# A change to a kernel

A Trainium2 kernel in raw Bass. Each change is traced through the code before it is run; then its result is given, and at the end why.

## The inputs

From the reference program:

~~~python
D_MODEL = 1024
BATCH = 1
SEQ = 256
DEPTH = 1
DEC_BATCH = 8
DEC_SEQ = 1
PAST_LEN = 1024
PAGE_SIZE = 128
H_A = 8
DH_A = 64
Q_BLOCK = 128
FORGET_BIAS = 7.0
H_B = 4
DK_B = 64
DV_B = 128
GLA_RANK = 16
GLA_TAU = 16.0
GLA_CHUNK = 64
N_EXPERTS = 32
TOP_K = 4
D_FF = 1024
SWIGLU_LIMIT = 7.0
SWIGLU_ALPHA = 1.702
MOE_BLOCK = 128
RMS_EPS = 1e-6
W_A = H_A * DH_A
WK_B = H_B * DK_B
WV_B = H_B * DV_B
IN_SIZES = (W_A, W_A, W_A, H_A, WK_B, WK_B, WV_B, WV_B, GLA_RANK, D_MODEL, D_MODEL)
D_IN = sum(IN_SIZES)
kernel_name = "fox_gla_parallel_moe_adaln_step"
_drawn_inputs = setup_inputs
def setup_inputs(seed: int = 0) -> dict:
    key = jax.random.key(seed)
    ks = jax.random.split(key, 40)
    n_pages = PAST_LEN // PAGE_SIZE
    n_phys = (DEC_BATCH * n_pages * 5) // 4
    f32 = jnp.float32
    def nrm(k, shape, scale):
        return jax.random.normal(k, shape, f32) * scale
    L = DEPTH
    d = D_MODEL
    inputs = {
        "x_prompt": nrm(ks[0], (BATCH, SEQ, d), 1.0),
        "x_sample": nrm(ks[1], (DEC_BATCH, DEC_SEQ, d), 1.0),
        "c_prompt": nrm(ks[2], (BATCH, d), 1.0),
        "c_sample": nrm(ks[3], (DEC_BATCH, d), 1.0),
        "cache_k": nrm(ks[4], (L, n_phys, PAGE_SIZE, H_A, DH_A), 1.0),
        "cache_v": nrm(ks[5], (L, n_phys, PAGE_SIZE, H_A, DH_A), 1.0),
        "cache_logf": jax.nn.log_sigmoid(FORGET_BIAS + nrm(ks[6], (L, n_phys, PAGE_SIZE, H_A), 1.0)),
        "state_gla": nrm(ks[7], (L, DEC_BATCH, H_B, DK_B, DV_B), 0.5),
        "page_table": jax.random.permutation(ks[8], n_phys)[:DEC_BATCH * n_pages]
                          .reshape(DEC_BATCH, n_pages).astype(jnp.int32),
        "g_mix": 1.0 + nrm(ks[9], (L, d), 0.01),
        "g_ffn": 1.0 + nrm(ks[10], (L, d), 0.01),
        "g_final": 1.0 + nrm(ks[11], (d,), 0.01),
        "w_ada": nrm(ks[12], (L, d, 6 * d), 0.5 * d ** -0.5),
        "b_ada": nrm(ks[13], (L, 6 * d), 0.01),
        "w_in": nrm(ks[14], (L, d, D_IN), d ** -0.5),
        "b_f": FORGET_BIAS + nrm(ks[15], (L, H_A), 0.5),
        "w_alpha": nrm(ks[16], (L, GLA_RANK, WK_B), GLA_RANK ** -0.5),
        "b_alpha": nrm(ks[17], (L, WK_B), 0.5),
        "g_gla": 1.0 + nrm(ks[18], (L, WV_B), 0.01),
        "w_branch": nrm(ks[19], (L, W_A + WV_B, d), W_A ** -0.5),
        "w_o": nrm(ks[20], (L, d, d), d ** -0.5),
        "w_router": nrm(ks[21], (L, d, N_EXPERTS), d ** -0.5),
        "b_router": nrm(ks[22], (L, N_EXPERTS), 0.01),
        "w_gu": nrm(ks[23], (L, N_EXPERTS, d, 2 * D_FF), d ** -0.5),
        "b_gu": nrm(ks[24], (L, N_EXPERTS, 2 * D_FF), 0.01),
        "w_d": nrm(ks[25], (L, N_EXPERTS, D_FF, d), D_FF ** -0.5),
        "b_d": nrm(ks[26], (L, N_EXPERTS, d), 0.01),
    }
    return inputs
def setup_inputs(seed=0):
    import zlib
    import numpy as np
    out = dict(_drawn_inputs(seed))
    spreads = {}
    factors = {'cache_k': 6.706,
     'cache_v': 5.467,
     'cache_logf': 200.0,
     'g_mix': 3.969,
     'g_ffn': 13.88,
     'g_final': 187.055,
     'g_gla': 30.05,
     'b_router': 24.821,
     'b_gu': 100.561,
     'b_d': 200.0}
    for name, (base, spread) in spreads.items():
        noise = np.random.default_rng([zlib.crc32(name.encode()), seed]).standard_normal(out[name].shape)
        drawn = base * np.exp(spread * noise) if base else spread * noise
        out[name] = __import__('jax').numpy.asarray(drawn.astype(out[name].dtype))
    for name, factor in factors.items():
        out[name] = (out[name] * factor).astype(out[name].dtype)
    return out
~~~

## The kernel

This version passes the check below. Parts that the changes do not touch are left out, as marked.

~~~python
from contextlib import ExitStack
import concourse.bass as bass
import numpy as np
from concourse import mybir
F32 = mybir.dt.float32
I32 = mybir.dt.int32
U32 = mybir.dt.uint32
ALU = mybir.AluOpType
ACT = mybir.ActivationFunctionType
AX_X = mybir.AxisListType.X
P = 128
D = 1024
KT = D // P
TP = 256
NS = 8
T = TP + NS
HA, DH = 8, 64
WA = HA * DH
HB, DK, DV = 4, 64, 128
CH = 64
NCH = TP // CH
PAGES, PAGE, N_PHYS = 8, 128, 80
NE, TOPK, FF = 32, 4, 1024
# ... lines 24 to 30 left out
EPS = 1e-6
# ... lines 32 to 39 left out
TOK_TILES = [(0, 128), (128, 128), (256, 8)]
# ... lines 41 to 45 left out
WIN = {"qa": (QA, 512), "ka": (KA, 512), "va": (VA, 512), "fqk": (QB, 512), "vb": (VB, 512),
# ... lines 47 to 49 left out
SLOT = 512 * KT
# ... lines 51 to 57 left out
VEC_ROWS = {"b_ada": (0, 48), "g_mix": (48, 8), "g_ffn": (56, 8), "g_final": (64, 8), "g_gla": (72, 4),
# ... lines 59 to 61 left out
def decoder_step(nc, x_prompt, x_sample, c_prompt, c_sample, cache_k, cache_v, cache_logf, state_gla,
# ... lines 63 to 66 left out
    with ExitStack() as ctx:
# ... lines 68 to 71 left out
        ps = ctx.enter_context(nc.psum_tensor("ps", [P, 8, 512], F32))
        ring = sb("ring", [P, SLOTS, SLOT])
        early = sb("early", [P, 2 * D + SLOT])
        zone = sb("zone", [P, 8656 + SLOT])
        spare_1024 = sb("spare_1024", [P, FF])
        ident = sb("ident", [P, P])
        ones = sb("ones", [P, P])
        before = sb("before", [P, P])
        after = sb("after", [P, P])
# ... lines 81 to 92 left out
        v_tok = sb("v_tok", [P, 2, WA])
        oT = sb("oT", [P, 4, T])
        attn = sb("attn", [P, 4, 384])
        gla_S = sb("gla_S", [P, NCH, 2, DV])
        f_tok = sb("f_tok", [P, 5, HA])
        dec_scores = sb("dec_scores", [P, HA * NS, PAGES])
        small = sb("small", [P, N_SMALL])
        rows_512 = sb("rows_512", [P, 512])
        def part(base, rows, off, *dims):
            n = int(np.prod(dims))
            ap = base[rows, off:off + n]
            if len(dims) == 2:
                return ap.rearrange("p (a b) -> p a b", b=dims[1])
            if len(dims) == 3:
                return ap.rearrange("p (a b c) -> p a b c", b=dims[1], c=dims[2])
            return ap
        def feature_columns(k):
            return slice((k // 2) * 2 * P + k % 2, (k // 2 + 1) * 2 * P, 2)
        ALLP = slice(0, P)
# ... lines 112 to 126 left out
        rbT = part(zone, ALLP, 5280, 4, T)
# ... lines 128 to 142 left out
        moving = part(zone, ALLP, 9424, HB, TP)
# ... lines 144 to 148 left out
        fT = part(attn_flat, slice(0, HA), 384, T)
        f_nabs = part(attn_flat, slice(0, HA), 648, T)
        alrT = part(attn_flat, slice(32, 48), 912, T)
        masked = rows_512[:, :]
        kd_tok = tok[:, 0, 0:512].rearrange("p (i c k) -> p i c k", i=2, c=NCH)
        stack = tok[:, 1:3, :].rearrange("p a b -> p (a b)").rearrange("p (c h v) -> p c h v", c=NCH, h=HB)
        c_rows = hT[0:9, :, :].rearrange("p a b -> p (a b)")[:, 0:D]
        junk = hT[:, :, :].rearrange("p a b -> p (a b)")[:, D + 64:2 * D + 64]
# ... lines 157 to 164 stand in the diff
        xg = part(zone, ALLP, 2112, KT, 4, CAP)
        gate_hid = part(zone, ALLP, 4160, 2 * FF)
        hid = part(zone, ALLP, 5184, FF)
        first_gate, first_sig = part(zone, ALLP, 4160, FF), spare_1024
        sig_ps = ps[:, 0:2, :].rearrange("p a b -> p (a b)")
        up_ps = ps[:, 2:4, :].rearrange("p a b -> p (a b)")
        b_gu_rows = part(zone, ALLP, 6208, 512)
        pick = part(zone, ALLP, 6720, 2, 4, PCAP)
        put = part(zone, ALLP, 7168, 3, 4, CAP)
        putT = part(zone, ALLP, 7936, 2, T)
        place = part(zone, ALLP, 8464, 3, NE)
        gates = part(zone, ALLP, 8560, 3, NE)
# ... lines 177 to 184 left out
        spare = {6: [[(gate_hid, 0, 2 * FF)], [(ye_tok[0], 0, FF), (ye_tok[1], FF, FF)]],
                 7: [[(zone, 0, 2 * FF)], [(oT_flat, 0, FF), (spare_1024, FF, FF)]]}
        def columns_in(homes, c):
            for home, c0, width in homes:
                if c0 <= c * 512 < c0 + width:
                    return home[:, c * 512 - c0:(c + 1) * 512 - c0]
        expert_row = dec_scores[:, :, :].rearrange("p a b -> p (a b)")[:, 0:4 * CAP].rearrange("p (e c) -> p e c", c=CAP)
        sample_acc = dec_scores[:, :, :].rearrange("p a b -> p (a b)")[:, 4 * CAP:4 * CAP + KT * NS].rearrange("p (k c) -> p k c", c=NS)
        at = [0]
        def tiny(rows, *dims):
            off = at[0]
            at[0] += int(np.prod(dims))
            assert at[0] <= N_SMALL, at[0]
# ... lines 198 to 203 stand in the diff
        qb_new = tiny(P, 2, NS, 2)
        s_new = tiny(P, HA, NS)
        f_diag = tiny(NS, HA, NS)
# ... lines 207 to 212 stand in the diff
        o_new = tiny(P, 4, NS)
        o_past = tiny(P, 4, NS)
        assert at[0] >= 512
        small_early = small[:, 0:512]
# ... lines 217 to 252 left out
        vector_full, vector_free = sem("vector_full"), sem("vector_free")
# ... lines 254 to 260 left out
        def sig(name):
            if name not in named:
                named[name] = sem("s_" + name)
            return named[name]
        v_index, a_index, q_index = {}, {}, {}
# ... lines 266 to 296 left out
        def load_pages(eng, item, half, done, slot_free):
            slot = landing[item][0]
            rows = (cache_k if item[0] == "K" else cache_v)[0].rearrange("n s h d -> n s (h d)")
# ... lines 300 to 303 left out
            for j, page in zip(order, pages):
                eng.dma_start(ring[:, slot, j * WA:(j + 1) * WA],
                              rows[bass.ds(page, 1), :, :].rearrange("a s c -> (a s) c")).then_inc(done, 16)
        block = ctx.enter_context(nc.Block())
        @block.tensor
        def _(pe):
            def vector_bank(ahead=0):
                n = len(v_index) + ahead
                if n >= 3:
                    pe.wait_ge(vector_free, n - 2)
                return ps[:, 2 + n % 3, :]
            def vector_filled(ins, name):
                ins.then_inc(vector_full, 1)
                v_index[name] = len(v_index) + 1
# ... lines 318 to 325 left out
            def from_vector(name):
                pe.wait_ge(vector_free, v_index[name])
            def from_scalar(name):
                pe.wait_ge(scalar_free, a_index[name])
# ... lines 330 to 334 left out
            def transpose(out, in_):
                n = in_.shape[0]
                return pe.transpose(out, in_, ident[0:n, 0:n])
            pe.wait_ge(sig("ones"), 1)
# ... lines 339 to 411 left out
            def project(item, col, width, name, last=False, free=True, halfway=None):
                w = slot_ap(item)[:, 0:WIN[item][1] * KT].rearrange("p (k c) -> p k c", k=KT)
                c0 = col - WIN[item][0]
# ... lines 415 to 470 left out
            for k in range(KT):
                pe.matmul(bank[0:HA, 0:T], w_f[:, k, :], hT[:, k, :], start=(k == 0), stop=(k == KT - 1),
                          skip_group_check=True)
                ins = pe.matmul(bank[32:48, 0:T], w_alr[:, k, :], hT[:, k, :], start=(k == 0), stop=(k == KT - 1),
                                skip_group_check=True)
# ... lines 476 to 543 left out
            def pair_scores(i):
                banks = [vector_bank(), vector_bank(ahead=1)]
                last = [None, None]
                for t in range(2):
                    c0, n = (0, P) if t == 0 else (P, 2 * P)
                    for f in range(2):
                        half = slice(64 * f, 64 * f + 64)
                        pe.matmul(banks[f][:, c0:c0 + n], qT[half, i, t * P:(t + 1) * P], kT[half, i, 0:n],
                                  start=True, stop=False)
                    for f in range(2):
                        half, row = slice(64 * f, 64 * f + 64), 64 * f + 2 * i + f
                        last[f] = pe.matmul(banks[f][:, c0:c0 + n], ident[half, row:row + 1].to_broadcast([64, P]),
                                            neg_cum[half, 0:n], start=False, stop=True)
                for f in range(2):
                    vector_filled(last[f], f"scores{2 * i + f}")
            def head_turn(h):
                pe.wait_ge(sig("probs"), h + 1)
                bank = scalar_bank()
# ... lines 562 to 583 stand in the diff
                if m == 0:
                    arrived(pe, item)
                project(item, WIN[item][0] + m * P, P, f"{item}_{m}", last=(m == 3))
            def cached_values(i):
                item, group = f"V{i}", i // 4
                arrived(pe, item)
                pe.wait_ge(*second_half_landed(item))
                v = slot_ap(item)[:, 0:PAGES * WA].rearrange("p (j c) -> p j c", j=PAGES)
                for n in range(PAGES):
                    b, j = page_of(item, n)
                    row = 32 * (b % 4)
                    ins = pe.matmul(ps[row:row + HA, 5 + group, :], dec_scores[:, b:HA * NS:NS, j], v[:, n, :],
                                    start=(j == 0), stop=(j == PAGES - 1), skip_group_check=True)
                release(ins, item)
# ... lines 598 to 606 left out
            for s in range(11):
                if s == 6:
                    cached_values(1)
                if s < HA and s % 2 == 0:
                    pair_scores(s // 2)
                if s == 1:
                    pe.wait_ge(sig("dec_max"), 1)
                    bank = vector_bank()
                    vector_filled(transpose(bank[0:64, 0:P], dec_max), "dec_maxT")
                if s == 3:
                    pe.wait_ge(sig("dec_diag"), 1)
                    bank = vector_bank()
# ... lines 619 to 627 stand in the diff
                elif s in (1, 3, 4):
# ... lines 629 to 641 stand in the diff
                for c in (2 * c2, 2 * c2 + 1):
                    for h in range(HB):
                        i, other = h // 2, 64 - 64 * (h % 2)
                        c0 = (c % 2) * 256 + i * DV
                        ins = pe.matmul(bank[other:other + 64, c0:c0 + DV], vbT[:, h, c * CH:(c + 1) * CH],
# ... lines 647 to 650 left out
            for i in range(2):
                banks, last = [vector_bank(), vector_bank(ahead=1)], [None, None]
                for c in range(NCH):
                    for f in range(2):
                        half, other = slice(64 * f, 64 * f + 64), slice(64 - 64 * f, 128 - 64 * f)
# ... lines 656 to 661 left out
            for i in range(2):
                for c in range(NCH):
                    for f in range(2):
                        half, other = slice(64 * f, 64 * f + 64), slice(64 - 64 * f, 128 - 64 * f)
                        c0 = (i * NCH + c) * 64
# ... lines 667 to 672 left out
            from_scalar("kd_tok1")
            for i in range(2):
                banks, last = [vector_bank(), vector_bank(ahead=1)], [None, None]
                for c in range(NCH):
                    for f in range(2):
                        half, other = slice(64 * f, 64 * f + 64), slice(64 - 64 * f, 128 - 64 * f)
                        last[f] = pe.matmul(banks[f][half, c * DV:(c + 1) * DV], kd_tok[other, i, c, :],
                                            stack[other, c, 2 * i + f, :], start=True, stop=True)
                for f in range(2):
                    vector_filled(last[f], f"kv{i}{f}")
# ... lines 683 to 702 stand in the diff
            pe.wait_ge(sig("values_cleared"), 2)
            state = slot_ap("state")[:, 0:NS * 2 * DV].rearrange("p (b i v) -> p b i v", b=NS, i=2)
            for b4 in range(2):
                for i in range(2):
                    for g in range(4):
                        c0 = (2 * b4 + i) * DV
                        ins = pe.matmul(ps[32 * g:32 * g + 2, 5, c0:c0 + DV], qb_new[:, i, 4 * b4 + g, :],
                                        state[:, 4 * b4 + g, i, :], start=True, stop=True, skip_group_check=True)
# ... lines 711 to 727 stand in the diff
            modulate(8, ps[:, 7, :], [0])
            gate_tile()
            modulate(8, ps[:, 7, :], [1, 2])
            gate_tile()
            modulate(8, ps[:, 7, :], [3])
            wb = [slot_ap(f"wb{n}")[:, 0:4096].rearrange("p (k c) -> p k c", k=4) for n in range(2)]
            def branch_tile(n, m):
                bank = vector_bank()
                for k in range(4):
                    ins = pe.matmul(bank[:, 0:T], wb[n][:, k, m * P:(m + 1) * P], (oT[:, :, :], obT)[n][:, k, :],
                                    start=(k == 0), stop=(k == 3))
                vector_filled(ins, f"y{n}_{m}")
# ... lines 740 to 743 left out
            for m in range(KT):
# ... lines 745 to 747 left out
                if m == 4:
                    pe.wait_ge(sig("w_r"), 32)
                    from_vector("modT2")
                    bank = vector_bank()
                    for k in range(KT):
                        rows = slice(NE * (k % 4), NE * (k % 4) + NE)
                        ins = pe.matmul(bank[rows, 0:9], w_r[:, k, :], modT[:, 24 + k, 0:9],
                                        start=(k < 4), stop=(k >= 4), skip_group_check=True)
                    vector_filled(ins, "shift_parts")
                if m == 5:
                    from_vector("shift_parts")
                    bank = vector_bank()
                    pe.matmul(bank[:, 0:NE], shift_parts[:, 0:1].to_broadcast([P, P]), row_in_32, start=True, stop=True)
# ... lines 761 to 767 stand in the diff
            wo = [slot_ap(f"wo{n}")[:, 0:4096].rearrange("p (k c) -> p k c", k=KT) for n in range(2)]
            pe.wait_ge(sig("wr_gain"), 1)
            pe.wait_ge(sig("sums_cleared"), 1)
            def raw_logits(numbers):
                pe.wait_ge(sig("x1"), numbers[-1] + 1)
                for k in numbers:
                    rows = slice(NE * (k % 4), NE * (k % 4) + NE)
                    pe.matmul(ps[rows, 5, 0:TP], wr_gain[:, k, :], xT[:, k, 0:TP],
                              start=(k < 4), stop=(k >= 4), skip_group_check=True)
                pe.wait_ge(sig("xs_gain"), numbers[-1] + 1)
                for k in numbers:
                    rows = slice(NE * (k % 4), NE * (k % 4) + NE)
# ... lines 780 to 821 left out
            def gate_bias(par, banks):
                for c in banks:
                    for j in range(2):
                        rows = slice(NE * c, NE * c + NE)
                        pe.matmul(ps[64 * j:64 * j + CAP, c, :], expert_row[rows, 2 * par + j, :],
                                  b_gu_rows[rows, :], start=True, stop=False,
                                  skip_group_check=True)
            pe.wait_ge(sig("rows_ready"), 1)
            pe.wait_ge(sig("b_gu_rows"), 64)
            pe.wait_ge(vector_free, len(v_index))
# ... lines 832 to 898 left out
            def gate_up(q, par, edge, cold, gone, half_by_half=False, between=None, by_tile=False, in_halves=False, units=False):
# ... lines 900 to 905 left out
                for k in range(KT):
# ... lines 907 to 921 left out
                    for c in order:
                        for j in range(2):
                            cols = slice(c * 512, (c + 1) * 512)
                            if in_spare:
                                rows = columns_in(spare[k][j], c)
                            elif units and (j, k) in unit:
                                rows = columns_in(unit[j, k], c)
                            else:
                                rows = w[:, j, cols] if by_tile else w_two[j][:, k % 2, cols]
# ... lines 931 to 942 left out
            def turn_last_hidden(rnd, q, n):
# ... lines 944 to 949 left out
                for k in range(2):
                    c0 = (n // 2) * 2 * P + k * P
# ... lines 952 to 1136 left out
        def _(act):
# ... lines 1138 to 1144 left out
            for name, (r0, n) in VEC_ROWS.items():
# ... lines 1146 to 1148 left out
                src = row(vectors[name], n // 2, 2 * P) if name != "g_final" else g_final.rearrange("(r p) -> r p", p=2 * P)
# ... lines 1150 to 1154 left out
            def take(name):
                act.wait_ge(scalar_full, a_index[name])
                return ps[:, (a_index[name] - 1) % 2, :]
            def copy_out(dst, name, rows=P, cols=T, func=ACT.Copy, scale=1.0):
                bank = take(name)
                src = bank[0:rows, 0:cols]
                if len(dst.shape) == 3:
                    src = src.rearrange("p (a b) -> p a b", b=dst.shape[2])
                nc.scalar.activation(dst, src, func, scale=scale).then_inc(scalar_free, 1)
# ... lines 1164 to 1178 left out
            nc.scalar.activation(rstd, rstd, ACT.Sqrt).then_inc(sig("x_rms"), 1)
            def take_rows(n, bank_no):
                act.wait_ge(sig(f"mod{n}_full"), 1)
                if n:
                    act.wait_ge(vector_full, v_index["o_past1" if n == 1 else "modT1"])
# ... lines 1184 to 1197 left out
            act.wait_ge(vector_free, v_index["shift1"])
# ... lines 1199 to 1242 left out
            def head_exp(h):
# ... lines 1244 to 1247 left out
                nc.scalar.activation(sc[:, P:3 * P], sc[:, P:3 * P], ACT.Exp,
                                     bias=row_max[:, 2 * h + 1:2 * h + 2],
                                     accum_out=row_sum[:, 2 * h + 1:2 * h + 2]).then_inc(sig("exps"), 1)
            def head_turned(h):
                if h >= 2 and h % 2 == 0:
                    act.wait_ge(sig("pv_even"), h // 2)
                if h >= 2 and h % 2 == 1:
                    act.wait_ge(vector_full, v_index[f"o{h // 2 - 1}"])
                copy_out(attn[:, 2 + h % 2, :], f"turned{h}", cols=3 * P)
            gate_names = [f"{item}_{m}" for item in ("ga0", "ga1", "gb0", "gb1") for m in range(4)]
            def take_gates(n, func=ACT.Sigmoid):
                for _ in range(n):
                    name = gate_names.pop(0)
                    m = 4 * int(name[2]) + int(name[4])
                    copy_out(gaT[m] if name[1] == "a" else gbT[:, m, :], name, func=func)
            act.wait_ge(sig("stored_early"), 16 * 6)
            take_gates(4)
            for s in range(HA + 1):
                if s == 4:
                    act.wait_ge(sig("dec_shift"), 1)
                    nc.scalar.activation(dec_scores[:, :, :], dec_scores[:, :, :], ACT.Exp)
                    nc.scalar.activation(s_new, s_new, ACT.Exp).then_inc(sig("dec_probs"), 1)
# ... lines 1270 to 1278 left out
            for c2 in range(2):
                bank = take(f"vb_tok{c2}")
                for f in range(2):
                    other = slice(64 - 64 * f, 128 - 64 * f)
                    for c in (2 * c2, 2 * c2 + 1):
                        ins = nc.scalar.activation(
                            stack[other, c, f:HB:2, :],
                            bank[other, (c % 2) * 256:(c % 2) * 256 + 256].rearrange("p (i v) -> p i v", v=DV), ACT.Copy)
                ins.then_inc(scalar_free, 1)
            for f in range(2):
                other = slice(64 - 64 * f, 128 - 64 * f)
                nc.scalar.activation(kd_tok[other, :, :, :].rearrange("p i c k -> p (i c k)"), take(f"kd_tok{f}")[other, :],
                                     ACT.Copy).then_inc(scalar_free, 1)
            act.wait_ge(scalar_free, a_index["ga1_3"])
# ... lines 1293 to 1303 stand in the diff
                    act.wait_ge(sig(x_ready), k + 1)
                    nc.scalar.activation(sq_zone[:, k % 4, :], xT[:, k, :], ACT.Square).then_inc(sig(sq_ready), 1)
            squares("x1", "x1_sq")
            act.wait_ge(*routed("x1_var"))
            nc.scalar.activation(x1_inv, x1_inv, ACT.Sqrt).then_inc(sig("x1_rms"), 1)
# ... lines 1309 to 1340 left out
            def take_last_hidden(rnd, q, n):
# ... lines 1342 to 1345 left out
                c0 = (n // 2) * 2 * P
                nc.scalar.activation(hidT[:, 2 * n:2 * n + 2, :].rearrange("p a b -> p (a b)"),
                                     ps[:, 6 + n % 2, c0:c0 + 2 * P], ACT.Copy).then_inc(sig("hid_taken" if n < 2 else "read"), 1)
            def last_sigmoid(rnd, q, n):
                cols = slice(n * 2 * P, (n + 1) * 2 * P)
# ... lines 1351 to 1370 left out
            def finish(rnd, q):
# ... lines 1372 to 1376 left out
                for t in range(2):
                    act.wait_ge(sig("x2_turned"), rnd * 3 + (t + 1))
                    nc.scalar.activation(squares_of[t], ps[:, 2 * t:2 * t + 2, :].rearrange("p a b -> p (a b)"),
                                         ACT.Square, accum_out=x2_ss[:, t:t + 1]).then_inc(sig("x2_sq"), 1)
# ... lines 1381 to 1437 left out
        def _(dve):
            steps = [0]
            def chain(ins):
                steps[0] += 1
                ins.then_inc(vstep, 1)
                dve.wait_ge(vstep, steps[0])
            def take(name):
                dve.wait_ge(vector_full, v_index[name])
                return ps[:, 2 + (v_index[name] - 1) % 3, :]
            def give(ins, name, then_read=False):
                ins.then_inc(vector_free, 1)
                if then_read:
                    dve.wait_ge(vector_free, v_index[name])
            V = nc.vector
            vec = {name: vecT[:, r0:r0 + n] for name, (r0, n) in VEC_ROWS.items()}
            def across(ap, n):
                return ap.unsqueeze(2).to_broadcast([ap.shape[0], ap.shape[1], n])
# ... lines 1455 to 1467 left out
            V.tensor_scalar(rstd, ssq, 1.0 / D, EPS, ALU.mult, ALU.add).then_inc(sig("x_var"), 1)
# ... lines 1469 to 1479 left out
            def modulation_half(half, name):
                first = KT * (1 - half)
                b = vec["b_ada"][:, first:first + KT].rearrange("p (q j) -> p q j", j=2)
                give(V.tensor_tensor(modT[:, first:first + KT, :].rearrange("p (q j) c -> p q j c", j=2),
                                     take(name)[:, 0:256].rearrange("p (j q c) -> p q j c", j=2, q=4)[:, :, :, 0:9],
                                     b.unsqueeze(3).to_broadcast([P, 4, 2, 9]), ALU.add),
                     name, then_read=True)
# ... lines 1487 to 1497 left out
            V.scalar_tensor_tensor(out=gain1[:, :, :], in0=modT[:, KT:2 * KT, :], scalar=1.0,
                                   in1=across(vec["g_mix"], 9), op0=ALU.add, op1=ALU.mult).then_inc(sig("gain1"), 1)
# ... lines 1500 to 1611 left out
            give(V.tensor_copy(past_lf, take("past_lf")[:, :].rearrange("p (a j) -> p a j", j=PAGES)), "past_lf",
                 then_read=True)
# ... lines 1614 to 1646 left out
            ds_ = dec_scores[:, :, :]
            chain(V.tensor_tensor(ds_, ds_, past_bias, ALU.add))
            chain(V.tensor_reduce(dec_max, ds_, AX_X, ALU.max))
            V.tensor_tensor(dec_max, dec_max, s_new.rearrange("p h b -> p (h b)"), ALU.max)\
                .then_inc(sig("dec_max"), 1)
# ... lines 1652 to 1657 left out
            def head_mask(h):
                bank = take(f"scores{h}")
                if h >= 2:
                    dve.wait_ge(scalar_full, a_index[f"turned{h - 2}"])
# ... lines 1662 to 1678 left out
            def mask_values(group):
                dve.wait_ge(*freed[f"V{4 * group + 3}"])
                V.tensor_tensor(masked.rearrange("p (h d) -> p h d", h=HA),
                                ps[:, 5 + group, :].rearrange("p (h d) -> p h d", h=HA),
                                across(head_of_row, DH), ALU.mult).then_inc(sig("masked"), 1)
# ... lines 1684 to 1688 left out
            inv = dec_inv.rearrange("p h b -> p (h b)")
            inv4 = dec_inv.rearrange("p (i f) b -> p i f b", f=2)
            for s in range(10):
                if s < HA:
                    head_mask(s)
                if s == 1:
                    bank = take("dec_maxT")
                    give(V.tensor_reduce(dec_m, bank[0:64, 0:P], AX_X, ALU.max), "dec_maxT", then_read=True)
                    V.tensor_scalar(dec_diag, ident[0:64, 0:64], dec_m, None, ALU.mult).then_inc(sig("dec_diag"), 1)
                if s == 3:
                    give(V.tensor_copy(dec_top, take("dec_top")[:, 0:64]), "dec_top", then_read=True)
                    V.tensor_tensor(ds_, ds_, dec_top.unsqueeze(2).to_broadcast([P, HA * NS, PAGES]), ALU.subtract)
                    V.tensor_tensor(s_new, s_new, dec_top.rearrange("p (h b) -> p h b", b=NS), ALU.subtract)\
                        .then_inc(sig("dec_shift"), 1)
                if s < HA:
# ... lines 1704 to 1713 stand in the diff
                        half = slice(64 * f, 64 * f + 64)
                        ins = V.tensor_tensor(o_new[half, :, :], vT[half, :, TP:T], p_new[half, :, f, :], ALU.mult)
                    chain(ins)
                if s % 2 == 1 and s >= 3:
# ... lines 1718 to 1723 stand in the diff
                if s == 8:
                    state_keys()
            dve.wait_ge(sig("v_stored"), 16)
            mask_values(0)
# ... lines 1728 to 1730 left out
            for i in range(2):
                for f in range(2):
                    other = slice(64 - 64 * f, 128 - 64 * f)
                    bank = take(f"A{i}{f}")
                    give(V.copy_predicated(moving[other, 2 * i + f, :].rearrange("p (c t) -> p c t", t=CH),
# ... lines 1736 to 1754 left out
            dve.wait_ge(vector_free, v_index["kv11"])
            state = slot_ap("state")[:, 0:NS * 2 * DV].rearrange("p (b i v) -> p b i v", b=NS, i=2)
            arrived(dve, "state")
            dve.wait_ge(sig("al_exp"), 4)
            chain(V.tensor_tensor(state, state, la_new.rearrange("p i b -> p b i").unsqueeze(3)
                                  .to_broadcast([P, NS, 2, DV]), ALU.mult))
            for f in range(2):
                half = slice(64 * f, 64 * f + 64)
                ins = V.tensor_copy(qb_new[half, :, :, f], qbT[half, :, TP:T])
            dve.wait_ge(sig("v_all"), 32)
            v_all = slot_ap("state")[:, NS * 2 * DV:2 * NS * 2 * DV].rearrange("p (b i v) -> p b i v", b=NS, i=2)
            chain(V.tensor_tensor(v_all, v_all, kbT[:, :, TP:T].rearrange("p i b -> p b i").unsqueeze(3)
# ... lines 1767 to 1798 stand in the diff
                give(V.tensor_tensor(hT[:, m, :], take(f"y0_{m}")[:, 0:T], gaT[m], ALU.mult), f"y0_{m}")
                if m == 0:
                    modulation(2)
                    chain(V.scalar_tensor_tensor(out=gain2[:, :, :], in0=modT[:, 32:32 + KT, :], scalar=1.0,
                                                 in1=across(vec["g_ffn"], 9), op0=ALU.add, op1=ALU.mult))
# ... lines 1804 to 1817 left out
            for m in range(KT):
                give(V.tensor_tensor(gbT[:, m, :], take(f"y1_{m}")[:, 0:T], gbT[:, m, :], ALU.mult), f"y1_{m}",
                     then_read=True)
# ... lines 1821 to 1828 left out
            for m in range(KT):
# ... lines 1830 to 1839 left out
                give(V.scalar_tensor_tensor(out=xT[:, m, 0:TP], in0=branch[:, 0:TP], scalar=modT[:, gate, 0:1],
                                            in1=xT[:, m, 0:TP], op0=ALU.mult, op1=ALU.add), f"out{m}",
                     then_read=True)
# ... lines 1843 to 1849 left out
            V.tensor_scalar(x1_inv, ps[:, 7, 0:3 + NS], 1.0 / D, EPS, ALU.mult, ALU.add).then_inc(routed("x1_var")[0], 1)
            dve.wait_ge(sig("x1_rms"), 1)
            V.reciprocal(x1_inv, x1_inv).then_inc(routed("x1_inv")[0], 1)
            dve.wait_ge(*routed("x1_inv"))
            dve.wait_ge(*routed("raw_summed"))
            for t in range(3):
                rows = TOK_TILES[t][1]
# ... lines 1857 to 1932 left out
            def last_swiglu(rnd, q):
                n = q * 2 + 1
                for part_no in range(4):
                    half, last = part_no // 2, part_no == 3
                    cols = slice(2 * P * part_no, 2 * P * part_no + 2 * P)
# ... lines 1938 to 2021 left out
            def finish(rnd, q):
# ... lines 2023 to 2035 left out
                V.tensor_tensor(sample_rows, new, across(vec["g_final"], NS), ALU.mult).then_inc(sig("x2_samples"), 1)
                for t in range(2):
                    dve.wait_ge(sig("x2_roots"), rnd * 3 + (t + 1))
                    chain(V.reciprocal(x2_inv[:, t:t + 1], x2_inv[:, t:t + 1]))
                    if t == 1:
                        dve.wait_ge(sig("x2_roots"), rnd * 3 + 3)
                        V.reciprocal(x2_inv[0:NS, 2:3], x2_inv[0:NS, 2:3]).then_inc(sig("x2_samples"), 1)
# ... lines 2043 to 2047 left out
            def rounds_and_gates():
# ... lines 2049 to 2060 left out
                V.tensor_tensor(gates, gates, across(rstd, NE), ALU.mult).then_inc(sig("gates"), 1)
# ... lines 2062 to 2075 left out
            with dve.If(rounds > 1):
                with dve.Fori(1, rounds) as rnd:
                    one_round(rnd)
                V.memset(eps_root, EPS).then_inc(sig("rounds_done"), 1)
        @block.sync
        def _(sp):
# ... lines 2082 to 2087 left out
            def load(item):
# ... lines 2089 to 2095 left out
                if item[0:3] == "ada":
                    a = int(item[3:])
                    part_no, kp = a // 4, a % 4
                    if part_no == 0:
                        c0 = D * (1 - a // 2)
                        sp.dma_start(dst[:, 0:4096].rearrange("p (k c) -> p k c", k=4),
                                     w_ada[0].rearrange("(k p) c -> p k c", p=P)[
                                         :, 4 * (a % 2):4 * (a % 2) + 4, c0:c0 + D]).then_inc(landed[s], 16)
# ... lines 2104 to 2113 left out
                elif item in WIN:
                    c0, n_cols = WIN[item]
                    for kk in range(2):
                        sp.dma_start(by_feature(dst[:, 0:n_cols * KT])[:, :, kk, :],
                                     w_in_rows[:, :, kk, c0:c0 + n_cols]).then_inc(landed[s], 16)
# ... lines 2119 to 2138 left out
            def store(dst, src):
                sp.dma_start(dst, src).then_inc(sig("stored_early"), 16)
            sp.dma_start(tok[:, 0:2, :], x_prompt[0].rearrange("(t p) d -> p t d", p=P)).then_inc(sig("x_tok"), 16)
            sp.dma_start(tok[0:NS, 2, :], x_sample.rearrange("b s d -> (b s) d")).then_inc(sig("x_tok"), 16)
            for item in ITEMS:
# ... lines 2144 to 2149 left out
                if item == "ga0":
                    sp.wait_ge(vector_free, v_index["f_tok"])
# ... lines 2152 to 2161 left out
            def load_spare(i, j, n):
                home, c0, width = spare[i][j][n]
                sp.dma_start(home[:, 0:width], gu[j, i // 2, :, i % 2, c0:c0 + width])\
                    .then_inc(sig("spares_landed"), 16)
            def load_unit(j, k):
                for home, c0, width in unit[j, k]:
                    sp.dma_start(home[:, 0:width], gu[4 * UNIT_QUAD + j, k // 2, :, k % 2, c0:c0 + width])\
                        .then_inc(sig("units_landed"), 16)
            def load_expert(kind, q, qq, par, edge, gone, phase_one=False, by_tile=False, units=False):
                for i in range(8 if kind == "gu" else 4):
                    number, slot, _ = expert_load(kind, i, q, par, edge, gone)
                    if units and i >= KT - 2:
# ... lines 2174 to 2180 stand in the diff
                            load_spare(6, 1, 1)
                        if i == 4:
                            sp.wait_ge(sig("mixed"), 1)
                        if i == 5:
                            load_spare(7, 0, 0)
# ... lines 2186 to 2266 left out
        def _(pool):
            nc.gpsimd.memset(ident[:, :], 0.0).then_inc(gstep, 1)
            nc.gpsimd.memset(ones[:, :], 1.0).then_inc(sig("ones"), 1)
            nc.gpsimd.memset(causal[:, :], 0.0).then_inc(gstep, 1)
            pool.wait_ge(gstep, 2)
            pool.wait_ge(sig("ones"), 1)
# ... lines 2273 to 2294 left out
            pool.wait_ge(vector_free, v_index["q_rows"])
# ... lines 2296 to 2302 left out
            pool.wait_ge(vector_free, v_index["vb_rows"])
# ... lines 2304 to 2308 left out
            for f in range(2):
                nc.gpsimd.dma_start(
                    slot_ap("state")[64 * f:64 * f + 64, NS * 2 * DV:2 * NS * 2 * DV]
# ... lines 2312 to 2317 left out
            nc.gpsimd.dma_start(gla_sample[0].rearrange("b (i f) k v -> (f k) (b i) v", f=2),
                                slot_ap("state")[:, 0:NS * 2 * DV].rearrange("p (a v) -> p a v", v=DV))\
                .then_inc(sig("state_stored"), 16)
            pool.wait_ge(vector_free, v_index["kv11"])
# ... lines 2322 to 2328 stand in the diff
            pool.wait_ge(sig("mixed"), 1)
            for c in range(4):
                nc.gpsimd.dma_start(b_gu_rows[NE * c:NE * c + NE, :], b_gu[0, :, c * 512:(c + 1) * 512])\
                    .then_inc(sig("b_gu_rows"), 16)
# ... lines 2333 to 2336 left out
_INS = ["x_prompt", "x_sample", "c_prompt", "c_sample", "cache_k", "cache_v", "cache_logf", "state_gla",
        "page_table", "g_mix", "g_ffn", "g_final", "w_ada", "b_ada", "w_in", "b_f", "w_alpha", "b_alpha",
        "g_gla", "w_branch", "w_o", "w_router", "b_router", "w_gu", "b_gu", "w_d", "b_d"]
_OUTS = [(1, TP, D), (NS, 1, D), (1, 1, TP, HA, DH), (1, 1, TP, HA, DH), (1, 1, TP, HA), (1, 1, HB, DK, DV),
# ... lines 2341 to 2355 left out
~~~

## The check

Each version is built for the chip and then run in the instruction-level simulator with its race detector on. The run must end, and the outputs must be finite and agree with the reference within bounds. A version can fail by a data race, a semaphore race, a deadlock, NaN or inf, wrong values, a read of memory that it has not written, or a refusal by the build. The simulator fills memory that was never written with NaN and refuses most reads of bytes that still belong to an earlier tile. The race detector takes semaphore waits and drains, with what follows from them, as order. Queue order serves between TensorE's matmuls and transposes, except in the row-tile case below; on another engine it does not order a compute instruction's write after an earlier compute instruction's read, whatever the distance. It also counts as data races, when nothing orders them, two engines on one PSUM bank and 32-partition quadrant, reads included; two matmuls from different row tiles of one tiling mode into one bank and quadrant; and two Pool instructions in which different Q7 cores both read or both write the same 16 partitions, the cores being counted from each operand's start partition. A wait on an engine's compute instruction covers its earlier compute instructions. Most reads of SBUF or PSUM bytes last written under another tensor's name are refused, padding included.

## Change 1, to the kernel above

~~~diff
--- before.py
+++ after.py
@@ -157,8 +157,8 @@
         rstd_diag = attn[:, 0, :].rearrange("p (t c) -> p t c", t=3)
         al_nabs = part(zone, ALLP, 8400, 2, T)
         new_rows = part(attn_flat, ALLP, 1024, 4, DV)
-        ob_sq = part(zone, ALLP, 2112, 4, T)
-        ob_rs = ob_sq
+        ob_tok = part(zone, ALLP, 2112, 8, DV)
+        ob_sq = part(zone, ALLP, 3136, 8 + 4, DV)
         obT = part(zone, ALLP, 0, 4, T)
         vb_rows = rows_512[0:NS, :]
         lf_rows = gla_S[0:NS * PAGES, :, :, :].rearrange("p a b c -> p (a b c)")
@@ -198,6 +198,7 @@
             return part(small, slice(0, rows), off, *dims)
         row_max = tiny(P, 16)
         row_sum = tiny(P, 16)
+        ob_rms = row_sum[:, 0:12]
         row_inv = tiny(P, 16)
         b_last = tiny(P, 2 * NCH)
         la_new = tiny(P, 2, NS)
@@ -207,6 +208,7 @@
         f_new = tiny(P, HA, NS)
         dec_max = tiny(P, HA * NS)
         dec_top = tiny(P, HA * NS)
+        dec_part = dec_max
         q_shift = dec_max[:, 0:36].rearrange("p (i c) -> p i c", c=9)
         dec_diag = tiny(HA * NS, HA * NS)
         dec_inv = tiny(P, HA, NS)
@@ -562,22 +564,19 @@
                 for j in range(3):
                     ins = transpose(bank[:, j * P:(j + 1) * P], attn[:, h % 2, j * P:(j + 1) * P])
                 scalar_filled(ins, f"turned{h}")
-            pv_bank = [None]
-            def head_values(h):
-                from_scalar(f"turned{h}")
-                if h % 2 == 0:
-                    pv_bank[0] = vector_bank()
-                half = slice(64 * (h % 2), 64 * (h % 2) + 64)
-                out = pv_bank[0][half, :]
-                pT = attn[:, 2 + h % 2, :]
-                v = v_tok[:, :, h * DH:(h + 1) * DH]
-                pe.matmul(out[:, 0:P], v[:, 0, :], pT[:, 0:P], start=True, stop=True)
-                pe.matmul(out[:, P:2 * P], v[:, 0, :], pT[:, P:2 * P], start=True, stop=False)
-                ins = pe.matmul(out[:, P:2 * P], v[:, 1, :], pT[:, 2 * P:3 * P], start=False, stop=True)
-                if h % 2 == 1:
-                    vector_filled(ins, f"o{h // 2}")
-                else:
-                    ins.then_inc(sig("pv_even"), 1)
+            def pair_values(i):
+                for f in range(2):
+                    from_scalar(f"turned{2 * i + f}")
+                bank = vector_bank()
+                for n, (t, c0) in enumerate(((0, 0), (0, P), (1, P))):
+                    for f in range(2):
+                        h, half = 2 * i + f, slice(64 * f, 64 * f + 64)
+                        ins = pe.matmul(bank[half, c0:c0 + P], v_tok[:, t, h * DH:(h + 1) * DH],
+                                        attn[:, 2 + f, n * P:(n + 1) * P], start=(n < 2), stop=(n != 1),
+                                        skip_group_check=True)
+                        if n == 2 and f == 0:
+                            ins.then_inc(sig("pv_even"), 1)
+                vector_filled(ins, f"o{i}")
             gate_tiles = [(item, m) for item in ("ga0", "ga1", "gb0", "gb1") for m in range(4)]
             def gate_tile():
                 item, m = gate_tiles.pop(0)
@@ -619,9 +618,6 @@
                     vector_filled(pe.matmul(bank[:, 0:64], ones[0:64, :], dec_diag, start=True, stop=True), "dec_top")
                 if s == 5:
                     pe.wait_ge(sig("dec_probs"), 1)
-                    bank = vector_bank()
-                    vector_filled(pe.matmul(bank[:, :], ones[:, :], dec_scores[:, :, :].rearrange("p a b -> p (a b)"),
-                                            start=True, stop=True), "dec_sums")
                     pe.wait_ge(sig("values_cleared"), 1)
                 if s in (0, 2):
                     gate_tile()
@@ -629,13 +625,16 @@
                     modulate(4, ps[:, 7, :], [{1: 0, 3: 1, 4: 2}[s]])
                 elif s in (5, 7, 8):
                     cached_values(s - 5)
+                if s == 5:
+                    pe.wait_ge(sig("dec_shift"), 2)
+                    bank = vector_bank()
+                    vector_filled(pe.matmul(bank[:, 0:HA * NS], ones[:, :], dec_part, start=True, stop=True), "dec_sums")
                 if s in (7, 8):
                     gate_tile()
                 if 1 <= s <= HA:
                     head_turn(s - 1)
                 if s % 2 == 1 and 3 <= s < HA + 3:
-                    head_values(s - 3)
-                    head_values(s - 2)
+                    pair_values((s - 3) // 2)
             pe.wait_ge(sig("vb_tok_free"), 1)
             for c2 in range(2):
                 bank = scalar_bank()
@@ -683,20 +682,34 @@
                 cached_values(4 + i)
             cached_values(6)
             gate_tile()
-            def gla_output(h):
-                other = slice(64 - 64 * (h % 2), 128 - 64 * (h % 2))
+            def gla_outputs(g):
                 bank = vector_bank()
-                for c in range(NCH):
-                    rows = other if c == 0 else ALLP
-                    ins = pe.matmul(bank[:, c * CH:(c + 1) * CH], stack[rows, c, h, :],
-                                    moving[rows, h, c * CH:(c + 1) * CH], start=True, stop=True)
-                vector_filled(ins, f"ob{h}")
+                for f in range(2):
+                    h = 2 * g + f
+                    other = slice(64 - 64 * f, 128 - 64 * f)
+                    for t in range(2):
+                        c0 = (2 * f + t) * DV
+                        for c in (2 * t, 2 * t + 1):
+                            rows, tokens = other if c == 0 else ALLP, slice(CH * (c % 2), CH * (c % 2) + CH)
+                            ins = pe.matmul(bank[tokens, c0:c0 + DV], moving[rows, h, c * CH:(c + 1) * CH],
+                                            stack[rows, c, h, :], start=True, stop=True, skip_group_check=True)
+                vector_filled(ins, f"ob{g}")
+            def turn_outputs():
+                pe.wait_ge(sig("ob_var_scaled"), 2)
+                for g in range(2):
+                    bank = vector_bank()
+                    for n in range(4):
+                        ins = transpose(bank[:, n * P:(n + 1) * P], ob_tok[:, 4 * g + n, :])
+                    vector_filled(ins, f"obT{g}")
+                bank = vector_bank()
+                for n in range(4):
+                    ins = transpose(bank[:, n * P:(n + 1) * P], new_rows[:, n, :])
+                vector_filled(ins, "ob_new")
             pe.wait_ge(sig("qe"), 1)
             from_vector("kv11")
-            for h in range(HB):
-                if h == 2:
-                    cached_values(7)
-                gla_output(h)
+            gla_outputs(0)
+            cached_values(7)
+            gla_outputs(1)
             turn_values(1)
             gate_tile()
             pe.wait_ge(sig("state_new"), 1)
@@ -711,17 +724,8 @@
             ins.then_inc(sig("new_rows_full"), 1)
             freed["state"] = (sig("new_rows_full"), 1)
             gate_tile()
-            pe.wait_ge(sig("new_rows_taken"), 1)
-            bank = vector_bank()
-            for n in range(4):
-                ins = transpose(bank[:, n * P:(n + 1) * P], new_rows[:, n, :])
-            vector_filled(ins, "ob_new")
             modulate(4, ps[:, 7, :], [3])
-            pe.wait_ge(sig("ob_sq"), 1)
-            for h in range(HB):
-                bank = vector_bank()
-                vector_filled(pe.matmul(bank[:, 0:T], ones[:, :], ob_sq[:, h, :], start=True, stop=True),
-                              f"ob_ss{h}")
+            turn_outputs()
             gate_tile()
             turn_modulation(1)
             gate_tile()
@@ -761,7 +765,7 @@
                     vector_filled(pe.matmul(bank[0:NS, NE:2 * NE], shift_parts[:, 1:9], row_in_32, start=True,
                                             stop=True), "shift_logits")
             arrived(pe, "wb1")
-            pe.wait_ge(sig("gla_done"), 1)
+            from_vector("ob_new")
             for m in range(KT):
                 branch_tile(1, m)
             arrived(pe, "wo0")
@@ -1293,11 +1297,17 @@
             for off in (6336, 1056):
                 late = part(zone, ALLP, off, 2 * T)
                 nc.scalar.activation(late, late, ACT.Sigmoid)
-            take_gates(3)
+            take_gates(2)
+            act.wait_ge(vector_free, v_index["ob1"])
+            nc.scalar.activation(ob_sq[:, 0:8, :], ob_tok, ACT.Square).then_inc(sig("ob_squares_root"), 1)
+            take_gates(1)
+            act.wait_ge(sig("new_rows_taken"), 1)
+            nc.scalar.activation(ob_sq[:, 8:12, :], new_rows, ACT.Square).then_inc(sig("ob_squares_root"), 1)
+            act.wait_ge(sig("ob_var_scaled"), 1)
+            nc.scalar.activation(ob_rms, ob_rms, ACT.Sqrt).then_inc(sig("ob_squares_root"), 1)
+            take_gates(1)
             take_rows(1, 7)
-            act.wait_ge(vector_free, v_index[f"ob_ss{HB - 1}"])
-            nc.scalar.activation(ob_rs, ob_rs, ACT.Sqrt).then_inc(sig("ob_rms"), 1)
-            take_gates(5)
+            take_gates(4)
             take_rows(2, 7)
             def squares(x_ready, sq_ready):
                 for k in range(KT):
@@ -1704,10 +1714,8 @@
                     head_norm(s)
                 if s == 5:
                     bank = take("dec_sums")
-                    dve.wait_ge(sig("dec_probs"), 1)
-                    give(V.tensor_reduce(inv, bank[:, :].rearrange("p (a j) -> p a j", j=PAGES), AX_X, ALU.add),
+                    give(V.tensor_tensor(inv, bank[:, 0:HA * NS], s_new.rearrange("p h b -> p (h b)"), ALU.add),
                          "dec_sums", then_read=True)
-                    chain(V.tensor_tensor(inv, inv, s_new.rearrange("p h b -> p (h b)"), ALU.add))
                     chain(V.reciprocal(inv, inv))
                     p_new = s_new.rearrange("p (i f) b -> p i f b", f=2)
                     for f in range(2):
@@ -1718,6 +1726,8 @@
                     i = (s - 3) // 2
                     give(V.tensor_copy(oT[:, i, 0:TP], take(f"o{i}")[:, 0:TP]), f"o{i}")
                 if s == 4:
+                    dve.wait_ge(sig("dec_probs"), 1)
+                    V.tensor_reduce(dec_part, ds_, AX_X, ALU.add).then_inc(sig("dec_shift"), 1)
                     decayed_rows()
                 if s == 6:
                     state_queries()
@@ -1767,32 +1777,39 @@
                                   .to_broadcast([P, NS, 2, DV]), ALU.mult))
             V.tensor_tensor(state, state, v_all, ALU.add).then_inc(sig("state_new"), 1)
             mask_values(1)
-            for h in range(HB):
-                give(V.tensor_copy(obT[:, h, 0:TP], take(f"ob{h}")[:, 0:TP]), f"ob{h}")
+            for g in range(2):
+                give(V.tensor_copy(ob_tok[:, 4 * g:4 * g + 4, :], take(f"ob{g}").rearrange("p (n v) -> p n v", v=DV)), f"ob{g}")
             add_values(1)
             chain(V.tensor_tensor(o_new, o_new, o_past, ALU.add))
             for f in range(2):
                 half = slice(64 * f, 64 * f + 64)
                 ins = V.tensor_tensor(oT[half, :, TP:T], o_new[half, :, :], inv4[half, :, f, :], ALU.mult)
             ins.then_inc(sig("oT"), 1)
+            dve.wait_ge(sig("ob_squares_root"), 1)
+            V.tensor_reduce(ob_rms[:, 0:8], ob_sq[:, 0:8, :], AX_X, ALU.add)
             dve.wait_ge(sig("new_rows_full"), 1)
             V.tensor_copy(new_rows, ps[:, 5, :].rearrange("p (n v) -> p n v", v=DV)).then_inc(sig("new_rows_taken"), 1)
+            dve.wait_ge(sig("ob_squares_root"), 2)
+            chain(V.tensor_reduce(ob_rms[:, 8:12], ob_sq[:, 8:12, :], AX_X, ALU.add))
+            V.tensor_scalar(ob_rms, ob_rms, 1.0 / DV, EPS, ALU.mult, ALU.add).then_inc(sig("ob_var_scaled"), 1)
+            dve.wait_ge(sig("ob_squares_root"), 3)
+            chain(V.reciprocal(ob_rms, ob_rms))
+            V.tensor_tensor(ob_tok, ob_tok, across(ob_rms[:, 0:8], DV), ALU.mult)
+            V.tensor_tensor(new_rows, new_rows, across(ob_rms[:, 8:12], DV), ALU.mult).then_inc(sig("ob_var_scaled"), 1)
+            def gated(h, src, cols):
+                in_rows = [ap.rearrange("p (b4 g) -> p b4 g", g=4) if cols.start else ap
+                           for ap in (obT[:, h, cols], rbT[:, h, cols])]
+                return V.scalar_tensor_tensor(out=in_rows[0], in0=src, scalar=vec["g_gla"][:, h:h + 1], in1=in_rows[1],
+                                              op0=ALU.mult, op1=ALU.mult)
+            for g in range(2):
+                bank = take(f"obT{g}")
+                for f in range(2):
+                    ins = gated(2 * g + f, bank[:, f * TP:(f + 1) * TP], slice(0, TP))
+                give(ins, f"obT{g}")
             bank = take("ob_new").rearrange("p (b4 i g x) -> p b4 i g x", b4=2, i=2, g=4)
-            for i in range(2):
-                for f in range(2):
-                    ins = V.tensor_copy(obT[:, 2 * i + f, TP:T].rearrange("p (b4 g) -> p b4 g", g=4), bank[:, :, i, :, f])
-            give(ins, "ob_new", then_read=True)
-            V.tensor_tensor(ob_sq, obT, obT, ALU.mult).then_inc(sig("ob_sq"), 1)
             for h in range(HB):
-                give(V.tensor_scalar(ob_rs[:, h, :], take(f"ob_ss{h}")[:, 0:T], 1.0 / DV, EPS, ALU.mult, ALU.add),
-                     f"ob_ss{h}", then_read=(h == HB - 1))
-            dve.wait_ge(sig("ob_rms"), 1)
-            chain(V.reciprocal(ob_rs, ob_rs))
-            chain(V.tensor_tensor(obT, obT, ob_rs, ALU.mult))
-            for h in range(HB):
-                ins = V.scalar_tensor_tensor(out=obT[:, h, :], in0=obT[:, h, :], scalar=vec["g_gla"][:, h:h + 1],
-                                             in1=rbT[:, h, :], op0=ALU.mult, op1=ALU.mult)
-            ins.then_inc(sig("gla_done"), 1)
+                ins = gated(h, bank[:, :, h // 2, :, h % 2], slice(TP, T))
+            give(ins, "ob_new")
             modulation(1)
             dve.wait_ge(scalar_free, a_index["gb1_3"])
             for m in range(KT):
@@ -2174,7 +2191,7 @@
                         continue
                     if phase_one and edge:
                         if i == 2:
-                            sp.wait_ge(sig("gla_done"), 1)
+                            sp.wait_ge(vector_free, v_index["ob_new"])
                             sp.wait_ge(sig("gla_stored"), 32)
                             load_spare(6, 0, 0)
                             load_spare(6, 1, 0)
@@ -2322,7 +2339,7 @@
             for i in range(2):
                 nc.gpsimd.dma_start(gla_prompt[0, 0, 2 * i:2 * i + 2].rearrange("f k v -> (f k) v"),
                                     gla_S[:, NCH - 1, i, :]).then_inc(sig("gla_stored"), 16)
-            pool.wait_ge(vector_free, v_index[f"ob{HB - 1}"])
+            pool.wait_ge(vector_free, v_index["ob1"])
             nc.gpsimd.dma_start(w_r.rearrange("p (u k) e -> p u (k e)", k=2),
                                 w_router[0].rearrange("(u p k) e -> p u (k e)", p=P, k=2)).then_inc(sig("w_r"), 16)
             nc.gpsimd.dma_start(b_r, b_router[0].partition_broadcast(P)).then_inc(sig("w_r"), 16)
~~~

### Trace

1. The hunks in order.
- Views: `ob_tok` is zone 2112..3136, `ob_sq` is zone 3136..4672, `ob_rms = row_sum[:, 0:12]`, `dec_part = dec_max`.
- PE `pair_values` replaces `head_values`, with the `pv_even` increment at n=2, f=0.
- PE `dec_sums` moves behind `cached_values(0)`, waits on `dec_shift` 2 and writes 64 columns.
- PE `gla_outputs` fills one vector bank per head pair. `turn_outputs` fills three banks behind `ob_var_scaled` 2.
- PE, SP and Pool wait on `vector_free` indices in place of `gla_done` and `ob3`.
- ACT gains two Squares and a Sqrt on `ob_squares_root`, with regrouped `take_gates`.
- DVE gains the `dec_part` reduce, the copies to `ob_tok`, the norm over v, and `gated`.

2. `pair_values`, flags. n=0 has start and stop on columns 0..128. n=1 has start on 128..256. n=2 accumulates on 128..256. Half f=0 writes partitions 0..63 and f=1 writes 64..127. Does f=1's start clear f=0's bits? The Trainium skill, PSUM — Partial Sum Buffer, says a first matmul clears bits for the bank only on the quadrants it writes, so the halves are independent. All operands span 128 rows, so there is one row tile. ACT overwrites `attn[:, 2]` after `pv_even` h//2; the increment sits on f=0's last read. `attn[:, 3]` waits for `vector_full` at `o{i}`.

3. `dec_sums`. `dec_shift` is 1 after the subtract at DVE s=3 and 2 after the reduce at s=4. The reduce first waits on `dec_probs`, which ACT raises only after its own wait on `dec_shift` 1, so that wait cannot be met by the second increment. The write to `dec_max` follows PE's `dec_maxT` transpose, which DVE took at s=1. Is there a cycle? DVE reaches the end of s=4 needing `scores4`, `dec_top`, `o0`, `turned2` and ACT's exps, all fed by PE trips up to s=4. PE waits in s=5. Fill order is `scores5`, `dec_sums`, `o1`; DVE takes in that order. `q_shift` aliases `dec_max[:, 0:36]`; its lines are left out. The `s_new` read is ordered by the `dec_probs` wait at s=4.

4. `gla_outputs(g)`, run by hand for g=0, all into one bank.
- f=0, t=0, c=0: `rows = other` = 64..128, output partitions 0..63, columns 0..128. This is a 64-row, 64-column tile at row 64.
- c=1: all 128 rows, output 64..127. c=2 and c=3 likewise use 128 rows, columns 128..256.
- f=1, t=0, c=0: `other = slice(64 - 64, 128 - 64)` = 0..64, `tokens = slice(0, 64)`, columns 256..384. This is a 64-row, 64-column tile at row 0.

5. Do these two c=0 matmuls collide? Both have K=64 and M=64, so they share one tiling mode. One starts at row 64 and the other at row 0, so they are different row tiles. Both write `bank[0:64, ...]`, quadrants 0 and 1 of the same bank. Disjoint columns do not help: the Trainium skill, PSUM — Partial Sum Buffer, states that different row tiles may not use one bank at the same time and that software must synchronise them. The check gives no queue order across row tiles of one tiling mode in one bank and quadrant.

6. Is there a wait between them? The body between the two holds only three `pe.matmul` calls with 128 rows. There is no `then_inc`, no `wait_ge` and no drain; the single `vector_filled(ins, f"ob{g}")` comes after the f loop. The removed `gla_output(h)` called `vector_bank()` once per head, so each fill of a bank received one half-row matmul only. The printed loops that alternate halves (`pair_scores`, `kv{i}{f}`) give each f its own bank with `vector_bank(ahead=1)`. The one possible closure is order carried through the three full-array matmuls, each pair being of a different tiling mode. The check names waits and drains as what carries order onward, and queue order is withheld from this pair. `skip_group_check=True` speaks, by its name, to accumulation groups. The pair stands unordered: a PSUM conflict in `gla_outputs(0)`, repeated in `gla_outputs(1)`.

7. Layout values. Bank column block n = 2f+t holds [token, v], copied to `ob_tok[:, 4g+n]`. The transpose puts [v, token] at columns n*128, so `bank[:, f*256:(f+1)*256]` is head 2g+f over 256 tokens. `ob_rms[:, 0:8]` indexes the same blocks. `new_rows` is normalised per row, the unused rows being cleared values (`values_cleared` 2), which give sqrt(EPS) and stay finite. `gated` reads one PSUM input only.

8. ACT and DVE handshake. Square 1 waits on `vector_free` at `ob1` and gives count 1. Square 2 waits on `new_rows_taken`, which DVE raises after seeing 1. Sqrt waits on `ob_var_scaled` 1, raised after DVE saw 2. Count 2 of `ob_var_scaled` follows DVE's wait on 3. Each wait has one possible increment. The unchained reduce into `ob_rms[:, 0:8]` is covered by the `chain` on the later reduce. The in-place scaling of `ob_tok` and `new_rows` follows the wait on 3, which covers both Squares.

9. Gate counts and cycles. 2+1+1+4 = 8, as before. PE issues gate tiles after `cached_values(6)`, `turn_values(1)`, the state matmuls, and so three before `turn_outputs`, plus s=7, s=8 earlier; lines 1270 to 1278, which take some gates, are left out. Before the Sqrt ACT takes three gates, the same three that preceded the old `ob_ss` wait, at a point where PE also stood blocked before its next `gate_tile()`. The third is issued after `new_rows_full` with no DVE dependence, and Square 2 then proceeds. The first two come after `gla_outputs(1)` at the latest, and DVE's copy of `ob1` does not depend on them. The fourth gate follows `turn_outputs` and comes after the Sqrt. `take_rows(1, 7)` is now later; the next printed writer of bank 7 comes after `turn_modulation(1)`, whose waits are left out. The waits form no cycle.

10. New footprint. `ob_sq` now reaches zone 4672, where the old one ended at 2112+1056 = 3168. Earlier tenants of 3168..4672 are defined in left-out lines. The printed `rbT` (5280 on), `late` (1056..1584 and 6336..6864) and `moving` (9424 on) lie outside it. The spare load into `gate_hid` (4160 on) waits on `vector_free` at `ob_new`, which covers DVE's reduces of `ob_sq`. `ob_rms` overwrites `row_sum` after its DVE readers in the s loop, with `chain` waits in between.

11. Weighing. Counts, layouts and semaphores hold up. The one fault that the printed lines show is step 6: two 64-row matmuls from row tiles 64 and 0 into one bank and quadrants 0 and 1, with no wait between them, on every schedule. It is met at `gla_outputs(0)`, before the norm section. The remaining doubt is whether the detector carries order through the full-array matmuls. The forecast is a data race from the PSUM bank conflict.

Verdict before the run: it fails with a data race (chance of passing: 33 in 100).

### Result

The version failed with a data race.

~~~text
PsumBankConflict: PSUM bank conflict (core 0): PE WRITE(ps) and the earlier PE WRITE(ps) both use PSUM bank 2, partitions 0-31, and nothing orders them: the earlier instruction is PE instruction #697 and engine PE is only synchronized with PE instructions through #672. PSUM collision: two Tensor Engine matmuls from different row tiles (stationary operands at SBUF partitions 64 and 0, tiling mode 64x64) write the same PSUM bank quadrant (partitions 0-63 and 0-63) without ordering. The PE array runs different row tiles of one tiling mode concurrently; on trn2 this is NRT error 1004 (PSUM_COLLISION) at 4 or more fp32 columns per matmul and silently wrong sums at 1-2 columns.
Prior Instruction I-951 :  PE Matmult wait:S[vector_free]>=46 out=[dt.float32@ps_set+1024:[[4096, 64], [1, 128]]] in=[dt.float32@early_set+394240:[[6144, 64], [1, 128]], dt.float32@zone_set+825552:[[12752, 64], [1, 64]]] start_tensor_calc=True stop_tensor_calc=True tile_size=(64, 64) tile_position=(64, 0) 
Current Instruction I-955 :  PE Matmult out=[dt.float32@ps_set+1280:[[4096, 64], [1, 128]]] in=[dt.float32@early_set+1152:[[6144, 64], [1, 128]], dt.float32@zone_set+9680:[[12752, 64], [1, 64]]] start_tensor_calc=True stop_tensor_calc=True tile_size=(64, 64) tile_position=(0, 0) 
~~~

## Trying a fix

Steps 5 and 6 found this: I-951 (tile 64, columns 0..128) and I-955 (tile 0, columns 256..384) are the c=0 matmuls of heads 0 and 1 in bank 2. A repair can separate opposite row tiles; banking heads of equal parity together does so without another bank.

~~~diff
--- before.py
+++ after.py
@@ -686,6 +686,6 @@
                 bank = vector_bank()
                 for f in range(2):
-                    h = 2 * g + f
-                    other = slice(64 - 64 * f, 128 - 64 * f)
+                    h = 2 * f + g
+                    other = slice(64 - 64 * g, 128 - 64 * g)
                     for t in range(2):
                         c0 = (2 * f + t) * DV
@@ -1805,5 +1805,5 @@
                 bank = take(f"obT{g}")
                 for f in range(2):
-                    ins = gated(2 * g + f, bank[:, f * TP:(f + 1) * TP], slice(0, TP))
+                    ins = gated(2 * f + g, bank[:, f * TP:(f + 1) * TP], slice(0, TP))
                 give(ins, f"obT{g}")
             bank = take("ob_new").rearrange("p (b4 i g x) -> p b4 i g x", b4=2, i=2, g=4)
~~~

Heads 0 and 2 now share the first bank and start at row 64; heads 1 and 3 share the second and start at row 0. The norm is per block, and `gated` names the same heads, so values and fill counts hold. Head 2 is read before `cached_values(7)`, but `qe` and `kv11` already precede both calls. The main doubt is a hidden overlap of `ob_tok` or `ob_sq` with left-out tenants; passing remains likelier. Chance of passing: 77 in 100.

The patched version passed the check.

The pass bears out the cause: with heads 0 and 2 in one bank and heads 1 and 3 in the other, the 64-row matmuls of a bank share one row tile. This cures the fault in the simulator and adds no wait; the patched version was not run on a chip. It gives up adjacent heads per bank, so head 2 is computed before `cached_values(7)`. A bank per `f` through `vector_bank(ahead=1)` was another place to mend.

## Why change 1 failed

The rule that decides the case is in the message and in the Trainium skill, PSUM — Partial Sum Buffer: different row tiles of one tiling mode must not write one bank and quadrant together, even at disjoint columns. Before the change `gla_output(h)` called `vector_bank()` per head, so each fill of a bank received one 64-row matmul, and the `vector_free` wait in `vector_bank()` stood before the bank was filled again. The message gives error 1004 on trn2 for such an overlap; whether the intervening matmuls separate the pair on a chip was not tried.

The trace in hindsight. The forecast was right. Steps 4 to 6 decided it and hold. The result settles the doubt of steps 6 and 11: the detector carries no order through the full-array matmuls. Steps 3, 9 and 10 rested on left-out lines (`q_shift`, the gate takes, the waits in `turn_modulation(1)`, earlier tenants of the `ob_sq` range); the patched version leaves that code unchanged and passes, which clears them for the simulator. Step 6's reading of `skip_group_check=True` was a guess from the name. Step 9 places the fourth gate after `turn_outputs`. The eight gates that ACT takes there are the last eight, and the printed code calls `gate_tile()` four times after `turn_outputs`, so unless a left-out line issues a later gate, the fourth is the one behind the state matmuls and the third comes before it. Its conclusion that no cycle forms is unaffected. The trace named no second fault beyond the repeat in `gla_outputs(1)`, which the repair also removes.

To carry over. When a change merges several heads' matmuls into one PSUM bank, list the start row, tile size and output partitions of every matmul with fewer than 128 rows. Two of one tiling mode from different row tiles into one bank and quadrant conflict unless a wait or an explicit drain, or what follows from them, orders them; moving them to separate banks or quadrants is another cure, as by grouping the heads so that each bank has one row tile; the check counts matmuls of another size between them as no order.
